# A change to a kernel

A Trainium2 kernel in Tile. Each change is traced through the code before it is run; then its result is given, and at the end why.

## The inputs

From the reference program:

~~~python
D_MODEL = 1024
BATCH = 1
SEQ = 256
DEPTH = 2
N_MIXERS = 2
N_SSM_LAYERS = (DEPTH + 1) // 2
N_ATTN_LAYERS = DEPTH // 2
SSM_WIDTH = D_MODEL
SSM_GROUP = 16
SSM_GROUPS = SSM_WIDTH // SSM_GROUP
SSM_STATE = 64
DT_MIN = 1e-3
DT_MAX = 1e-1
HEAD_DIM = 128
N_HEADS = D_MODEL // HEAD_DIM
ATTN_WIDTH = N_HEADS * HEAD_DIM
ROT_DIM = HEAD_DIM // 4
ROPE_THETA = 500000.0
MOBA_BLOCK = 256
MOBA_TOPK = 3
Q_CHUNK = 128
NORM_EPS = 1e-6
kernel_name = "hybrid_s5_moba_interleaved"
_drawn_inputs = setup_inputs
def setup_inputs(seed: int = 0) -> dict:
    key = jax.random.key(seed)
    ks = jax.random.split(key, 20)
    f32 = jnp.float32
    na, nb = N_SSM_LAYERS, N_ATTN_LAYERS
    G, P, C = SSM_GROUPS, SSM_STATE, SSM_GROUP
    x = jax.random.normal(ks[0], (BATCH, SEQ, D_MODEL), f32)
    norm_g = 1.0 + 0.02 * jax.random.normal(ks[1], (DEPTH, D_MODEL), f32)
    ssm_w_in = jax.random.normal(ks[2], (na, D_MODEL, 2 * SSM_WIDTH), f32) * D_MODEL ** -0.5
    ssm_a_re = -0.5 + 0.01 * jax.random.normal(ks[3], (na, G, P), f32)
    ssm_a_im = (jnp.pi * jnp.arange(P, dtype=f32))[None, None, :] + 0.01 * jax.random.normal(ks[4], (na, G, P), f32)
    ssm_log_dt = jax.random.uniform(ks[5], (na, G), f32, minval=float(np.log(DT_MIN)), maxval=float(np.log(DT_MAX)))
    ssm_b_re = jax.random.normal(ks[6], (na, G, P, C), f32) * (2 * C) ** -0.5
    ssm_b_im = jax.random.normal(ks[7], (na, G, P, C), f32) * (2 * C) ** -0.5
    ssm_c_re = jax.random.normal(ks[8], (na, G, C, P), f32) * P ** -0.5
    ssm_c_im = jax.random.normal(ks[9], (na, G, C, P), f32) * P ** -0.5
    ssm_d = jax.random.normal(ks[10], (na, SSM_WIDTH), f32)
    ssm_w_glu = jax.random.normal(ks[11], (na, SSM_WIDTH, SSM_WIDTH), f32) * SSM_WIDTH ** -0.5
    ssm_b_glu = 0.01 * jax.random.normal(ks[12], (na, SSM_WIDTH), f32)
    ssm_w_out = jax.random.normal(ks[13], (na, SSM_WIDTH, D_MODEL), f32) * SSM_WIDTH ** -0.5
    attn_w_in = jax.random.normal(ks[14], (nb, D_MODEL, 4 * ATTN_WIDTH), f32) * D_MODEL ** -0.5
    attn_q_gain = 1.0 + 0.02 * jax.random.normal(ks[15], (nb, HEAD_DIM), f32)
    attn_k_gain = 1.0 + 0.02 * jax.random.normal(ks[16], (nb, HEAD_DIM), f32)
    attn_w_out = jax.random.normal(ks[17], (nb, ATTN_WIDTH, D_MODEL), f32) * ATTN_WIDTH ** -0.5
    return {"x": x, "norm_g": norm_g, "ssm_w_in": ssm_w_in, "ssm_a_re": ssm_a_re,
            "ssm_a_im": ssm_a_im, "ssm_log_dt": ssm_log_dt, "ssm_b_re": ssm_b_re,
            "ssm_b_im": ssm_b_im, "ssm_c_re": ssm_c_re, "ssm_c_im": ssm_c_im,
            "ssm_d": ssm_d, "ssm_w_glu": ssm_w_glu, "ssm_b_glu": ssm_b_glu,
            "ssm_w_out": ssm_w_out, "attn_w_in": attn_w_in, "attn_q_gain": attn_q_gain,
            "attn_k_gain": attn_k_gain, "attn_w_out": attn_w_out}
def setup_inputs(seed=0):
    import zlib
    import numpy as np
    out = dict(_drawn_inputs(seed))
    spreads = {}
    factors = {'norm_g': 7.234,
     'ssm_a_re': 8.0,
     'ssm_a_im': 3.15,
     'ssm_log_dt': 3.205,
     'ssm_b_re': 4.369,
     'ssm_b_im': 4.462,
     'ssm_c_re': 4.43,
     'ssm_c_im': 4.402,
     'ssm_b_glu': 8.0,
     'attn_q_gain': 8.0,
     'attn_k_gain': 8.0}
    for name, (base, spread) in spreads.items():
        noise = np.random.default_rng([zlib.crc32(name.encode()), seed]).standard_normal(out[name].shape)
        drawn = base * np.exp(spread * noise) if base else spread * noise
        out[name] = __import__('jax').numpy.asarray(drawn.astype(out[name].dtype))
    for name, factor in factors.items():
        out[name] = (out[name] * factor).astype(out[name].dtype)
    return out
~~~

## The kernel

This version passes the check below. Parts that the changes do not touch are left out, as marked.

~~~python
import math
from contextlib import ExitStack, contextmanager
import numpy as np
import concourse.bass as bass
import concourse.tile as tile
from concourse import mybir
from concourse._compat import with_exitstack
import concourse._compat as _compat
def _warn_once_fixed(msg, *args, **kwargs):
    pass
_compat.warn_once_per_call_stack = _warn_once_fixed
_compat.log.warn_once_per_call_stack = _warn_once_fixed
F = mybir.dt.float32
FR = mybir.dt.float32r
I32 = mybir.dt.int32
AF = mybir.ActivationFunctionType
OP = mybir.AluOpType
ADD, SUB, MUL, MAX, MIN = OP.add, OP.subtract, OP.mult, OP.max, OP.min
D = 1024
S = 256
NG, NC, NP = 64, 16, 64
T = 4
M = S // T
H = 8
HD = 128
ROT = 32
EPS = 1e-6
MAGIC = 12582912.0
TWO_PI = float(np.float32(6.2831845))
C_ID, C_PM, C_MK, C_M, C_K, C_CS, C_SG, C_I16, C_RE, C_RU = 0, 128, 192, 320, 384, 388, 516, 518, 534, 536
C_N = 792
def constants():
    c = np.zeros((128, C_N), np.float32)
    c[:, C_ID:C_ID + 128] = np.eye(128)
    for g in range(NG):
        fq, j = divmod(g, 32)
        jp, j2 = divmod(j, 2)
        c[g, C_PM + jp * 4 + fq * 2 + j2] = 1.0
    q, k = np.arange(128)[:, None], np.arange(128)[None, :]
    c[:, C_MK:C_MK + 128] = np.where(k <= q, 0.0, -1e30)
# ... lines 41 to 59 left out
class Program:
    MARK = {"PE": 0, "DVE": 1, "ACT": 2, "POOL": 3, "SP": 4}
    ISSUE = {"SP": 620, "ACT": 650, "POOL": 1050}
    def __init__(self, sbuf, psum, paper):
        self.sbuf, self.psum, self.paper = sbuf, psum, paper
        self.ops, self.seen = [], {}
        self.turn, self.sizes, self.stand, self.last, self.prev, self.users, self.got = {}, {}, {}, {}, {}, {}, {}
        self.open, self.gone, self.log = None, set(), []
    def tile(self, shape, dt=F, name=None, bufs=1, psum=False):
# ... lines 69 to 74 left out
        t = self.paper.dram_tensor(f"{slot}_as_{k}", (128, size), dt).ap()
# ... lines 76 to 84 left out
    def real(self, x):
        if not hasattr(x, "tensor") or x.tensor.name not in self.stand:
            return x
        name = x.tensor.name
        if name not in self.got:
            slot, dt, size, psum = self.stand[name]
            self.got[name] = (self.psum if psum else self.sbuf).tile([128, size], dt, name=slot)
        t = self.got[name]
        y = bass.AP(tensor=t.tensor, offset=x.offset, ap=[list(d) for d in x.ap])
        return y if y.dtype == x.dtype else y.bitcast(x.dtype)
    def engine(self, handle, name):
        prog = self
        class Handle:
            def __getattr__(self, method):
                return lambda *a, **k: prog.add(handle, name, method, a, k)
        return Handle()
    @staticmethod
    def region(x):
        row = int(np.prod(x.tensor.shape[1:]))
        p, f = divmod(int(x.offset), row)
        idx = np.zeros(1, np.int64) + f
        for step, n in list(x.ap)[1:]:
            if step:
                idx = (idx[:, None] + step * np.arange(n)[None, :]).ravel()
        bits = np.zeros(row, np.uint8)
        bits[idx] = 1
        return x.tensor.name, p, p + x.ap[0][1], int.from_bytes(np.packbits(bits).tobytes(), "big")
    def add(self, handle, eng, method, a, k):
        aps = [x for x in a if hasattr(x, "tensor")] + [v for q, v in k.items() if hasattr(v, "tensor") and q not in ("out", "accum_out")]
        outs = [k[q] for q in ("out", "accum_out") if q in k]
        if "out" not in k:
            outs.append(aps.pop(0))
        onchip = lambda x: x.tensor.name in self.stand
        n = lambda x: int(np.prod(x.shape[1:]))
        out = outs[-1]
        psum = any(onchip(x) and self.stand[x.tensor.name][3] for x in aps + outs)
# ... lines 121 to 158 left out
        if eng == "PE":
            rows, m = aps[0].shape[0], n(aps[0])
            cycles = 2 * rows if method == "transpose" else n(aps[1]) * (1 if aps[0].dtype == FR else 4)
            first = int(aps[0].offset) // int(np.prod(aps[0].tensor.shape[1:]))
            op.parts.append((first, rows, max(1, 128 // m), cycles * rows / 128))
            op.columns = sum(w / min(side, sum(q[:2] == (f, r) for q in op.parts)) for f, r, side, w in op.parts)
        if eng == "ACT" and not dma:
            f = a[2] if len(a) > 2 else AF.Copy
            op.table = {AF.Silu: 0, AF.Sin: 0, AF.Gelu_apprx_tanh: 1, AF.Exp: 2}.get(f)
        if dma:
            run = out.ap[-1][1] if len(aps[0].ap) > 1 else 1
            run = min(aps[0].ap[-1][1], out.ap[-1][1]) if aps[0].ap[-1][0] == 1 else 1
            op.nbytes = int(np.prod(out.shape)) * 4 * (1 if run * 4 >= 512 else 2)
        for x, w in [(x, False) for x in aps] + [(x, True) for x in outs]:
            if not onchip(x):
                continue
# ... lines 175 to 196 left out
    def fixed(self):
        self.chain = {}
        yield
        self.chain = None
    @contextmanager
    def group(self):
        self.grouping, self.open = True, None
        yield
        self.grouping, self.open = False, None
    def lag(self, a, b, kind):
        if kind < 0:
            return None
        if a.nbytes:
            return 1000
        if a.eng == b.eng:
            return SAME[a.eng] if kind else 0
        return LAG.get((a.eng, b.eng), 70)
    def lay(self, after, way, forth):
        ops = self.ops
        left, ready = [0] * len(ops), [0.0] * len(ops)
        for row in after:
            for j, _ in row:
                left[j] += 1
        free = {e: 549.0 if e == "SP" else 550.0 for e in self.MARK}
        wait = {e: [o.i for o in ops if o.eng == e and not left[o.i]] for e in self.MARK}
        dma = hwdge = swdge = 0.0
        start, stop = [0.0] * len(ops), [0.0] * len(ops)
        table, columns = None, {}
        for _ in ops:
            t, e = min((max(free[e], min(ready[i] for i in w)), e) for e, w in wait.items() if w)
            able = [i for i in wait[e] if ready[i] <= t]
            i = max(able, key=lambda i: (way[i] - (4000 if ops[i].table not in (None, table) else 0), -i))
            o = ops[i]
            wait[e].remove(i)
# ... lines 231 to 234 left out
            if e == "PE" and forth:
                left_over, at = cost, t
                while left_over > 0:
                    tick = int(at // TICK)
                    pace = 1 if columns.get(tick - 1, 0) >= BUSY else 2
                    part = min(left_over, ((tick + 1) * TICK - at) / pace + 1e-6)
                    columns[tick] = columns.get(tick, 0) + o.columns * part / cost
                    left_over -= part
                    at += part * pace
                cost = at - t
            if o.nbytes and e != "POOL":
# ... lines 246 to 262 left out
    def order(self):
# ... lines 264 to 275 left out
        for _ in range(ROUNDS):
            start, stop = self.lay(succ, way, True)
            if best is None or max(stop) < best[0]:
                best = (max(stop), way)
            self.log.append((max(stop), 0))
            way = self.lay(pred, stop, False)[1]
        way = self.nudged(best[1], NUDGES)
        self.start, stop = self.lay(succ, way, True)
        self.log.append((max(stop), 0))
        return sorted(ops, key=lambda o: (self.start[o.i], o.i))
    def nudged(self, way, seeds):
        way, n = np.array(way), len(self.ops)
        engine = np.array([self.MARK[o.eng] for o in self.ops])
# ... lines 289 to 298 left out
    def emit(self):
        for o in self.order():
            for handle, method, a, k in o.calls:
                getattr(handle, method)(*map(self.real, a), **{q: self.real(v) for q, v in k.items()})
TICK, BUSY = 10240 / 3, 3600
SAME = {"PE": 0, "DVE": 127, "ACT": 140, "POOL": 95, "SP": 0}
LAG = {("ACT", "PE"): 250, ("ACT", "POOL"): 170, ("DVE", "ACT"): 128, ("DVE", "PE"): 230, ("DVE", "POOL"): 155,
       ("PE", "ACT"): 196, ("PE", "DVE"): 196}
ROUNDS = 6
NUDGES = (
)
WARM = 14
POOL_LO = range(8, 18)
ROT_B = (0, 1, 2, 3)
ROT_A, ROT_I, ROT_G = (1, 2, 3), (1, 2, 3), (1, 2, 3)
LATE = 3
NX, NP_, NZ, NT, NS = 3, 2, 3, 2, 3
TURNS = 3
N2 = 2
EV = ()
EV_G = ()
YZ_G = True
YL_G = ()
ADD_G = ()
PB_G = ()
HALVES = False
GLU_K = (0, 4, 1, 5, 2, 6, 3, 7)
@with_exitstack
def body(ctx: ExitStack, tc: tile.TileContext, x, norm_g, w_in1, a_re, a_im, log_dt, b_re, b_im,
# ... lines 328 to 330 left out
    prog = Program(ctx.enter_context(tc.tile_pool(name="sb", bufs=1)),
                   ctx.enter_context(tc.tile_pool(name="psum", bufs=1, space=bass.MemoryType.PSUM)),
                   type(nc)("TRN2", target_bir_lowering=False, num_devices=1))
    V, A, G = prog.engine(nc.vector, "DVE"), prog.engine(nc.scalar, "ACT"), prog.engine(nc.gpsimd, "POOL")
    PE, SP = prog.engine(nc.tensor, "PE"), prog.engine(nc.sync, "SP")
    tile_ = prog.tile
    def ap(t, off, dims):
        return bass.AP(tensor=t.tensor, offset=t.offset + off, ap=[list(d) for d in dims])
    def tt(e, o, a, b, op):
        e.tensor_tensor(out=o, in0=a, in1=b, op=op)
    def stt(e, o, a, s, b, op0, op1):
        e.scalar_tensor_tensor(o, a, s, b, op0=op0, op1=op1)
    def ts(e, o, a, s1, s2=None, op0=MUL, op1=None):
        if op1 is None:
            e.tensor_scalar(o, a, s1, None, op0=op0)
        else:
            e.tensor_scalar(o, a, s1, s2, op0=op0, op1=op1)
    def act(o, i, f=AF.Copy, **k):
        A.activation(o, i, f, **k)
    def bc(a, shape):
        return a.to_broadcast(shape)
    def acc():
        return tile_([128, 512], F, name="acc", bufs=2, psum=True)
    def uz():
        return tile_([128, 512], F, name="uz", bufs=2, psum=True)
    def wide():
        return tile_([128, 1024], F, name="wide", bufs=2, psum=True)
    plan = []
    raw, whl = {}, {}
    def plan_rows(w, width, col0, k):
        plan.append(ap(w, k * 128 * width + col0, [[width, 128], [1, 1024]]))
    def plan_n(w, width, col0):
        plan.append(ap(w, col0, [[width, 128], [128 * width, 8], [1, 128]]))
    def plan_cols(w, width, col0, k):
        plan.append(ap(w, 2 * k * 128 * width + col0, [[width, 128], [128 * width, 2], [1, 512]]))
# ... lines 366 to 382 left out
    AHEAD = 4
    def load_to(n):
        while state["load"] < min(n, len(plan)):
# ... lines 386 to 392 left out
            elif len(src.ap) == 4:
                dst = dst.rearrange("p (k f n) -> p k f n", k=2, f=2)
                for k in range(2):
                    SP.dma_start(dst[:, k], src[:, k])
                continue
            SP.dma_start(dst, src)
    def split_part(i, c0, c1):
        if i not in whl:
            load_to(i + 1)
            own = i < 16 or i % 2
            whl[i] = (tile_([128, 1024], FR, name="zh" if own else "X", bufs=NZ if own else NX),
                      tile_([128, 1024], FR, name="zl" if own else "xp", bufs=NZ if own else NP_))
        hi, lo = (w[:, c0:c1] for w in whl[i])
        act(hi, raw[i][:, c0:c1])
        tt(G if i in POOL_LO else V, lo, raw[i][:, c0:c1], hi.bitcast(F), SUB)
    def split_to(n):
        while state["split"] < min(n, len(plan)):
            i = state["split"]
            state["split"] += 1
            if i == 1:
                for c in (0, 512):
                    split_part(i, c, c + 512)
            elif i:
                split_part(i, 0, 1024)
            load_to(i + AHEAD)
    def mm3(o, lt, rt, start, stop):
        (lh, ll), (rh, rl) = lt, rt
        with prog.group():
            PE.matmul(o, lh, rh, start=start, stop=False)
            PE.matmul(o, lh, rl, start=False, stop=False)
            PE.matmul(o, ll, rh, start=False, stop=stop)
    _n = [0]
    def tmp(n, bufs=1):
        return tile_([128, 1024], F, name=n, bufs=bufs)
    def small(shape, dt=F):
        _n[0] += 1
        return tile_(shape, dt, name=f"s{_n[0]}")
# ... lines 430 to 435 left out
    for q in range(WARM):
        PE.matmul(pw0[:, 0:128], warm, warm, start=True, stop=True)
    nat = tile_([128, 5120], F, name="Y")
    an = nat[:64, 4608:4864].rearrange("p (r d q) -> p r d q", r=2, d=2)
# ... lines 440 to 444 left out
    def x_load(q, i, c0, c1):
        q.dma_start(x8[:, i, c0:c1], ap(x, i * 128 * D + c0, [[D, 128], [1, c1 - c0]]))
    def w_load(i, k):
        src = plan[i]
        if i not in raw:
            raw[i] = tile_([128, 1024], F, name="wr", bufs=AHEAD)
            state["load"] = i + 1
        SP.dma_start(raw[i].rearrange("p (k f n) -> p k f n", k=2, f=2)[:, k], src[:, k])
    G.dma_start(vn, ap(norm_g, 0, [[128, 16], [1, 128]]))
    with prog.fixed():
        w_load(0, 0)
        A.dma_start(cst[:, :C_PM], consts[:, :C_PM])
        x_load(SP, 0, 0, 256)
        x_load(A, 1, 0, 256)
        w_load(0, 1)
        x_load(SP, 0, 256, 512)
        x_load(SP, 1, 256, 512)
        w_load(1, 0)
        w_load(1, 1)
        x_load(SP, 0, 512, 1024)
        x_load(SP, 1, 512, 1024)
        SP.dma_start(cst[:, C_PM:], consts[:, C_PM:])
        bn = nat[:64, 0:3072].rearrange("p (r q c) -> p r q c", r=3, c=16)
        cn = nat[:, 3072:4608].rearrange("p (b r q) -> p b r q", b=8, r=3)
        for r, w in enumerate((b_re, b_im, b_re)):
            if r < 2:
                load_to(min(3 + r, AHEAD))
            SP.dma_start(bn[:, r].rearrange("p q c -> p (q c)"), ap(w, 0, [[1024, 64], [1, 1024]]))
        for r, w in enumerate((c_re, c_im, c_re)):
            SP.dma_start(cn[:, :, r], ap(w, 0, [[64, 128], [8192, 8], [1, 64]]))
    G.dma_start(ldn, ap(log_dt, 0, [[1, 64], [1, 1]]))
    for r, w in enumerate((a_re, a_im)):
# ... lines 477 to 480 left out
    for ct in range(4):
        j2, f = divmod(ct, 2)
        G.dma_start(dk[32 * ct + 16:32 * ct + 32], ap(d_skip, 512 * f + 16 * j2, [[1, 16], [32, 16]]))
    ident = cst[:, C_ID:C_ID + 128]
    perm = cst[:64, C_PM:C_PM + 64]
    mask = cst[:, C_MK:C_MK + 128]
    sgn, nsgn = cst[:, C_SG:C_SG + 1], cst[:, C_SG + 1:C_SG + 2]
    def rstd(ss, n, both=False):
        w = ss.shape[-1]
        ms = small([128, w])
        ts(V, ms, ss, 1.0 / n, EPS, MUL, ADD)
        r = small([128, w])
        G.tensor_tensor(out=r, in0=ms, in1=bc(mhalf, [128, w]), op=OP.pow)
        return (ms, r) if both else r
# ... lines 495 to 500 left out
    def x_turn8(k):
        p = wide() if k in (0, 1, 3, 5, 7) else px[0]
        px[0] = p
        p = p[:, S * (k % 2):S * (k % 2) + S]
        with prog.group():
            for i in range(2):
                PE.transpose(p[:, 128 * i:128 * i + 128], x8[:, i, 128 * k:128 * k + 128], ident)
        pm = p.rearrange("p (m s) -> p s m", s=4)
        hv, lv = (xx[:, k].rearrange("p (s m) -> p s m", s=4) for xx in (xh, xl))
        act(hv, pm, AF.Copy, scale=vec[:, k:k + 1])
        stt(V, lv, pm, vec[:, k:k + 1], hv.bitcast(F), MUL, SUB)
    px = [None]
    with prog.fixed():
        split_part(0, 0, 512)
        x_turn8(0)
# ... lines 516 to 525 left out
    ss1 = small([128, 2])
    junk = tmp("t2", N2)
    for i in range(2):
        A.activation(junk, x8[:, i], AF.Square, accum_out=ss1[:, i:i + 1])
# ... lines 530 to 535 left out
    V.tensor_copy(rum, pv0[:, 8:10])
    sa, sb, sx = tmp("t1", 2), tmp("t2", N2), tmp("X", NX)
    def cut(t, o, *dims):
        n = int(np.prod(dims))
        v = t[:, o:o + n]
        if len(dims) == 2:
            return v.rearrange("p (a b) -> p a b", a=dims[0])
        if len(dims) == 3:
            return v.rearrange("p (a b c) -> p a b c", a=dims[0], b=dims[1])
        return v
    lx, n1, n2, r1, r2, p1, dt, th, num, den, dn, iv, nr = (cut(sa, 64 * q, 64) for q in range(13))
    ts(V, lx, pt[:, 128:192], -87.0, 88.0, MAX, MIN)
    L = small([128, 2, 64])
    ts(V, n1, lx, 1.0 / math.log(2.0), MAGIC, MUL, ADD)
    act(L.rearrange("p a b -> p (a b)"), pt[:, 0:128])
    ts(V, n2, n1, MAGIC, op0=SUB)
# ... lines 552 to 560 left out
    LD = cut(sa, 832, 2, 64)
    tt(V, LD, L, bc(dt[:, None, :], [128, 2, 64]), MUL)
    act(th, LD[:, 0], AF.Tanh, scale=0.5)
    tau = small([128, 64])
    ts(V, tau, LD[:, 1], 1.0 / (2.0 * math.pi))
    an2 = cut(sb, 0, 2, 4, 64)
    kv = cst[:, C_K:C_K + 4]
    tt(V, an2[:, 1], bc(tau[:, None, :], [128, 4, 64]), bc(kv[:, :, None], [128, 4, 64]), MUL)
    ts(V, an2[:, 0], an2[:, 1], 0.25, op0=ADD)
    ar = cut(sx, 0, 2, 4, 64)
    ts(V, ar, an2, MAGIC, MAGIC, ADD, SUB)
    tt(V, an2, an2, ar, SUB)
    act(ar, an2, AF.Sin, scale=TWO_PI)
    ts(V, den, th, -1.0, 1.0, MUL, ADD)
    V.reciprocal(num, den)
    mg = small([128, 4, 64])
    stt(V, mg[:, 3], th, 1.0, num, ADD, MUL)
    tt(V, mg[:, 2], mg[:, 3], mg[:, 3], MUL)
    tt(V, mg[:, 0:2], mg[:, 2:4], bc(mg[:, 2:3], [128, 2, 64]), MUL)
    apw = small([128, 2, 4, 64])
    tt(V, apw, ar, bc(mg[:, None], [128, 2, 4, 64]), MUL)
    sq = cut(sx, 512, 2, 64)
    tt(V, sq, L, L, MUL)
    tt(V, dn, sq[:, 0], sq[:, 1], ADD)
    V.reciprocal(iv, dn)
    ts(V, nr, apw[:, 0, 3], -1.0, op0=ADD)
# ... lines 587 to 594 left out
    m1, m2 = cut(sb, 512, 2, 3, 64), cut(sx, 0, 2, 3, 64)
    for ri, m in ((0, m1), (1, m2)):
        tt(V, m, apw[:, :, 1:4], bc(ax[:, ri, 3][:, None, None, :], [128, 2, 3, 64]), MUL)
    tt(V, ax[:, 0, 0:3], m1[:, 0], m2[:, 1], SUB)
    tt(V, ax[:, 1, 0:3], m1[:, 1], m2[:, 0], ADD)
    bt = tile_([128, 2, 64, 16], F, name="BW")
    ct_ = tile_([128, 2, 64, 16], F, name="yT")
    bst, bsw, cst_, csw = bt[:, 0], bt[:, 1], ct_[:, 0], ct_[:, 1]
    def b_turn():
        for d, r in ((bst, 0), (bsw, 1)):
            p = wide()
            pv = p.rearrange("p (c i) -> p c i", c=16)
            for c in range(16):
                PE.transpose(pv[:, c], bn[:, r:r + 2, :, c].rearrange("p r q -> p (r q)"), perm)
            act(d, pv.rearrange("p c i -> p i c"), AF.Copy, scale=(1.0 if r == 0 else sgn))
    def c_turn():
        for d, r in ((cst_, 0), (csw, 1)):
            p = wide()
            for b in range(8):
                PE.transpose(p[:, 128 * b:128 * b + 128], cn[:, b, r:r + 2].rearrange("p r q -> p (r q)"), ident)
            pv = p.rearrange("p (f jp j c) -> p jp f j c", f=2, j=2, c=16)
            dv = d.rearrange("p (jp f j) c -> p jp f (j c)", f=2, j=2)
            for f in range(2):
                act(dv[:, :, f], pv[:, :, f].rearrange("p jp j c -> p jp (j c)"), AF.Copy, scale=(nsgn if r == 0 else 1.0))
    XT = {}
    X = {}
    def x_table(b):
        i = slice(16 * b, 16 * b + 16)
        sh = [128, 16, 4, 16]
        t, X[b] = tmp("tb", NT), tmp("X", NX)
        v = lambda t: t.rearrange("p (i s c) -> p i s c", i=16, s=4)
        aw = lambda ri: bc(ax[:, ri, :, i].rearrange("p s i -> p i s")[:, :, :, None], sh)
        tt(V, v(X[b]), aw(0), bc(bst[:, i][:, :, None, :], sh), MUL)
        tt(G, v(t), aw(1), bc(bsw[:, i][:, :, None, :], sh), MUL)
        tt(G if b in ADD_G else V, X[b], X[b], t, ADD)
    def x_turn(b):
        XT[b] = tile_([128, 8, 128], F, name="xp", bufs=NP_)
        for h in range(2):
            p = acc()
            for q in range(4):
                o = 512 * h + 128 * q
                PE.transpose(p[:, 128 * q:128 * q + 128], X[b][:, o:o + 128], ident)
            act(XT[b][:, 4 * h:4 * h + 4].rearrange("p a b -> p (a b)"), p)
    dm = small([128, 16, 16])
    tt(G, dm, bc(dk[:, :, None], [128, 16, 16]), bc(cst[:, C_I16:C_I16 + 16][:, None, :], [128, 16, 16]), MUL)
    UA = {}
    def u_step(hf, k):
        if k == 0:
            UA[hf] = [uz(), uz()]
        n = 4 * hf + k // 2
        split_to(n + 2)
        wh, wl = (w[:, 512 * (k % 2):512 * (k % 2) + 512] for w in whl[n])
        for e in range(2):
            lh, ll = (xx[:, k, 128 * e:128 * e + 128] for xx in (xh, xl))
            mm3(UA[hf][e], (lh, ll), (wh, wl), k == 0, k == 7)
    U = tile_([128, 16, 128], F, name="U2")
    def u_turn(hf):
        um = tile_([128, 16, 4, 16], F, name="um")
        far, near = (tile_([128, 1024], F, name="st", bufs=NS) for _ in range(2))
        for e in range(2):
            act(far[:, 512 * e:512 * e + 512], UA[hf][e], AF.Copy, scale=rum[:, e:e + 1])
        for q in range(2):
            for f in range(2):
                SP.dma_start(near.rearrange("p (e q x) -> p q e x", e=2, q=2)[64 * f:64 * f + 64, q],
                             far.rearrange("p (e f x) -> p f e x", e=2, f=2)[64 * q:64 * q + 64, f])
        act(um, near.rearrange("p (s j c) -> p j s c", s=4, c=16))
        for b in range(2):
            p = acc()
            for q in range(4):
                j = 8 * b + 2 * q
                PE.transpose(p[:, 128 * q:128 * q + 128], um[:, j:j + 2].rearrange("p j s c -> p (j s c)"), ident)
            jp = 8 * hf + 4 * b
            act(U[:, jp:jp + 4].rearrange("p a b -> p (a b)"), p)
    turns = {}
    a4 = small([128, 32])
    quarter = small([128, 1])
    G.memset(quarter, TWO_PI / 4)
    t4 = small([128, 32])
    def rotations(q):
        sh = [128, 8, M]
        mv = cst[:, C_M:C_M + M]
        EC, ES = turns[q] = [tile_(sh, F, name=n, bufs=TURNS) for n in ("EC", "ES")]
        if q in ROT_A:
            for j in range(8):
                act(ES[:, j], mv, AF.Copy, scale=t4[:, 8 * q + j:8 * q + j + 1])
        else:
            tt(G, ES, bc(t4[:, 8 * q:8 * q + 8][:, :, None], sh), bc(mv[:, None, :], sh), MUL)
        turn = tile_(sh, F, name="ys", bufs=2)
        if q in ROT_I:
            act(turn, ES, AF.Copy, bias=MAGIC)
            if q in ROT_G:
                act(turn, turn, AF.Copy, bias=-MAGIC)
                tt(G, ES, turn, ES, SUB)
            else:
                stt(V, ES, turn, MAGIC, ES, SUB, SUB)
        else:
            ts(V, turn, ES, MAGIC, MAGIC, ADD, SUB)
            tt(G if q in ROT_G else V, ES, turn, ES, SUB)
        if q in ROT_B:
            act(EC, ES, AF.Abs)
        else:
            ts(V, EC, ES, 0.0, op0=OP.abs_max)
        act(EC, EC, AF.Sin, scale=-TWO_PI, bias=quarter)
        act(ES, ES, AF.Sin, scale=-TWO_PI)
    for h in range(2):
        ln = slice(64 * h, 64 * h + 64)
        act(t4[ln], tau[ln].rearrange("p (x j) -> p x j", j=2)[:, :, h], AF.Copy, scale=4.0)
        act(a4[ln], mg[ln, 0].rearrange("p (x j) -> p x j", j=2)[:, :, h])
    def y_table(b):
        i = slice(16 * b, 16 * b + 16)
        sh = [128, 16, 4, 16]
        t, y = tmp("tb", NT), Y[:, i, 4:0:-1]
        v = lambda t: t.rearrange("p (i s c) -> p i s c", i=16, s=4)
        aw = lambda ri: bc(apw[:, ri, :, i].rearrange("p s i -> p i s")[:, :, :, None], sh)
        act(Y[:, i, 0], cst_[:, i])
        tt(V, y, aw(0), bc(cst_[:, i][:, :, None, :], sh), MUL)
        tt(G, v(t), aw(1), bc(csw[:, i][:, :, None, :], sh), MUL)
        tt(G if b + 4 in ADD_G else V, y, y, v(t), SUB)
    def k_table(b):
        p = acc()
        for jl in range(4):
            with prog.group():
              for f in range(2):
                for j2 in range(2):
                    i = jl * 4 + f * 2 + j2
                    ct = 2 * j2 + f
                    xv = X[b].rearrange("p (i x) -> p i x", i=16)
                    PE.matmul(p[32 * ct:32 * ct + 32, 64 * jl:64 * jl + 64], xv[:, i, 32:64],
                              Y[:, 16 * b + i, 0:4].rearrange("p k c -> p (k c)"), start=True, stop=True)
        pv = p[:, 0:256].rearrange("p (j k) -> p j k", j=4)
        x = slice(4 * b, 4 * b + 4)
        act(KS[:, x, 16:64], pv[:, :, 16:64])
        tt(V, KS[:, x, 0:16], pv[:, :, 0:16], dm[:, x], ADD)
    vts = {}
    def ssm_in(b):
        p = wide()
        for ri in range(2):
            for jl in range(4):
                for f in range(2):
                  with prog.group():
                    for j2 in range(2):
                        r = (ri + j2) % 2
                        o = 512 * r + (jl * 2 + f) * 64
                        rows = slice(64 * j2, 64 * j2 + 64)
                        PE.matmul(p[rows, o:o + 64], XT[b][rows, 2 * jl + f, 64 * r:64 * r + 64],
                                  U[rows, 4 * b + jl, 64 * f:64 * f + 64], start=True, stop=True)
        vts[b] = p
    PSTS = {}
    def rotate(b):
        ec, es = (t.rearrange("p a b -> p (a b)") for t in turns[b])
        dz = tile_([128, 8, M], F, name="D0", bufs=2)
        act(dz, bc(a4[:, 8 * b:8 * b + 8][:, :, None], [128, 8, M]))
        A.activation(dz[:, :, 0:1], dz[:, :, 0:1], AF.Copy, scale=0.0)
        d0 = dz.rearrange("p a b -> p (a b)")
        sh = [128, 2, 512]
        v = lambda t: t.rearrange("p (r x) -> p r x", r=2)
        q = v(vts[b])
        t1, t2, t3 = tmp("t1", 2), tmp("t2", N2), tmp("t3")
        if b in EV:
            act(t3, vts[b])
            q = v(t3)
        tt(V, v(t1), q, bc(ec[:, None, :], sh), MUL)
        tt(G if b in EV_G else V, v(t2), q[:, ::-1], bc(es[:, None, :], sh), MUL)
        tt(V, v(t1)[:, 0], v(t1)[:, 0], v(t2)[:, 0], ADD)
        tt(V, v(t1)[:, 1], v(t1)[:, 1], v(t2)[:, 1], SUB)
        for ri in range(2):
            V.tensor_tensor_scan(v(t2)[:, ri], d0, v(t1)[:, ri], 0.0, op0=MUL, op1=ADD)
        tt(V, v(t1), v(t2), bc(ec[:, None, :], sh), MUL)
        tt(G, v(t3), v(t2)[:, ::-1], bc(es[:, None, :], sh), MUL)
        pb = t2
        G.memset(pb.rearrange("p (g m) -> p g m", m=M)[:, :, 0:1], 0.0)
        m4 = lambda t: t.rearrange("p (r g m) -> p r g m", r=2, m=M)
        tt(G if b in PB_G else V, m4(pb)[:, 0, :, 1:], m4(t1)[:, 0, :, :M - 1], m4(t3)[:, 0, :, :M - 1], SUB)
        tt(G if b in PB_G else V, m4(pb)[:, 1, :, 1:], m4(t1)[:, 1, :, :M - 1], m4(t3)[:, 1, :, :M - 1], ADD)
        st = tile_([128, 4, 2, 128], F, name="st", bufs=NS)
        for j2 in range(2):
            for ri in range(2):
                SP.dma_start(st[64 * ri:64 * ri + 64, :, j2],
                                  v(pb)[64 * j2:64 * j2 + 64, ri].rearrange("p (a x) -> p a x", a=4))
        PSTS[b] = st
    yT = None
    def ssm_out(b):
        p = wide()
        for j2 in range(2):
            rows = slice(64 * j2, 64 * j2 + 64)
            for jl in range(4):
                jp = 4 * b + jl
                with prog.group():
                  for part in range(2):
                    for f in range(2):
                        o = p[64 * f:64 * f + 64, j2 * 512 + jl * 64:j2 * 512 + jl * 64 + 64]
                        if part == 0:
                            lt, rt = U[rows, jp, 64 * f:64 * f + 64], W[rows, 2 * jp + f]
                        else:
                            lt = PSTS[b][:, jl, j2, 64 * f:64 * f + 64]
                            rt = Y[:, jp * 4 + f * 2 + j2, 1:5].rearrange("p k c -> p (k c)")
                        PE.matmul(o, lt, rt, start=(part == 0), stop=(part == 1))
        ys = tile_([128, 4, 8, 16], F, name="ys", bufs=2)
        for j2 in range(2):
            act(ys[:, :, j2::2], p[:, 512 * j2:512 * j2 + 256].rearrange("p (j t c) -> p t j c", j=4, t=4))
        q = acc()
        for t in range(4):
            PE.transpose(q[:, 128 * t:128 * t + 128], ys[:, t].rearrange("p j c -> p (j c)"), ident)
        for f in range(2):
            n = 4 * f + b
            act(yT[:, n].rearrange("p (m t) -> p t m", t=4),
                q.rearrange("p (t f m) -> p t f m", t=4, f=2)[:, :, f], AF.Gelu_apprx_tanh)
    def w_table(hf):
        Wv = W.rearrange("p (jp f) x -> p jp f x", f=2)
        jp = slice(8 * hf, 8 * hf + 8)
        for s in range(4):
            for ct in range(4):
                j2, f = divmod(ct, 2)
                n = (4 - s) * 16
                SP.dma_start(Wv[64 * j2 + 16 * s:64 * j2 + 16 * s + 16, jp, f, 16 * s:64],
                                  KS[32 * ct + 16:32 * ct + 32, jp, 0:n])
    zz = tile_([128, 8, S], F, name="zz")
    def z_pair(m):
        p = uz()
        for n in (2 * m, 2 * m + 1):
            split_to(8 + n + 2)
            hi, lo = whl[8 + n]
            for k in range(8):
                o = slice(128 * k, 128 * k + 128)
                mm3(p[:, S * (n % 2):S * (n % 2) + S], (hi[:, o], lo[:, o]), (xh[:, k], xl[:, k]), k == 0, k == 7)
        zv = zz[:, 2 * m:2 * m + 2].rearrange("p a b -> p (a b)")
        tt(V, zz[:, 2 * m:2 * m + 2].rearrange("p a (m s) -> p a s m", s=4), p.rearrange("p (a s m) -> p a s m", a=2, s=4),
           bc(rrow.rearrange("p (m s) -> p s m", s=4)[:, None], [128, 2, 4, 64]), MUL)
        act(zv, zv, AF.Silu)
    b_turn()
    pr = acc()
    for i in range(2):
        PE.transpose(pr[:, 128 * i:128 * i + 128], bc(rs1[:, i:i + 1], [128, 128]), ident)
    rrow = tile_([128, S], F, name="rrow")
    act(rrow, pr[:, :S])
    for k in range(8):
        u_step(0, k)
    u_turn(0)
    for k in range(8):
        u_step(1, k)
    u_turn(1)
    c_turn()
    Y = tile_([128, 64, 5, 16], F, name="Y")
    KS = tile_([128, 16, 64], F, name="um")
    for b in range(4):
        x_table(b)
        x_turn(b)
        y_table(b)
        k_table(b)
        if b == 3:
            W = tile_([128, 32, 64], F, name="BW")
            G.memset(W, 0.0)
            for h in range(2):
                w_table(h)
            yT = tile_([128, 8, S], F, name="yT")
            ssm_out(0)
        rotations(b)
        ssm_in(b)
        rotate(b)
        z_pair(b)
    for b in range(1, 4):
        ssm_out(b)
    yh = tile_([128, 8, S], FR, name="ah")
    yl = tile_([128, 8, S], FR, name="al")
    for b in range(4):
        for n in (b, 4 + b):
            act(yh[:, n], yT[:, n])
            tt(G if b in YL_G else V, yl[:, n], yT[:, n], yh[:, n].bitcast(F), SUB)
    for n in range(8):
        if YZ_G:
            tt(G, yT[:, n], yT[:, n], zz[:, n], MUL)
        else:
            stt(V, yT[:, n], yT[:, n], 0.5, zz[:, n], MUL, MUL)
    late = tile_([128, 5120], F, name="Y")
    h1 = late[:, 2048:4096].rearrange("p (i d) -> p i d", i=2)
    for i in range(2):
        SP.dma_start(h1[:, i], ap(x, i * 128 * D, [[D, 128], [1, D]]))
    gts = {}
    hb = tile_([128, 8], F, name="hb")
    ts(V, hb, vec[:, 16:24], 0.5)
    def glu_tile(n):
        p = (uz, wide)[n % 2]()
        split_to(16 + n + 2)
        hi, lo = whl[16 + n]
        for k in GLU_K:
            o = slice(128 * k, 128 * k + 128)
            mm3(p[:, :S], (hi[:, o], lo[:, o]), (yh[:, k], yl[:, k]), k == GLU_K[0], k == GLU_K[-1])
        tg = tile_([128, 1024], F, name="st", bufs=NS)[:, :S]
        act(tg, p[:, :S], AF.Tanh, scale=0.5, bias=hb[:, n:n + 1])
        split_gated(n, tg, 1.0, yT[:, n], ADD, 0.5 if YZ_G else 1.0)
    def split_gated(n, a, s, b, op0, w=1.0):
        gt = tile_([128, 512], F, name="D0", bufs=2)[:, :S]
        stt(V, gt, a, s, b, op0, MUL)
        if n == 0:
            gts["h"] = tile_([128, 8, S], FR, name="U2")
            gts["l"] = tile_([128, 8, S], FR, name="BW")
        gh, gl = gts["h"][:, n], gts["l"][:, n]
# ... lines 892 to 894 left out
        else:
            act(gh, gt, AF.Copy, scale=w)
            stt(V, gl, gt, w, gh.bitcast(F), MUL, SUB)
        gts[n] = (gh, gl)
    def out_step(n, base, acc_, c, i, c0, c1):
        hi, lo = whl[base + n]
        gh, gl = gts[n]
        t, cs = slice(128 * i, 128 * i + 128), slice(512 * c + c0, 512 * c + c1)
        mm3(acc_, (gh[:, t], gl[:, t]), (hi[:, cs], lo[:, cs]), n == 0, n == 7)
    def out_product(base, halves):
# ... lines 905 to 909 left out
        for n in range(8 - LATE):
            split_to(base + n + 2)
            for part in parts:
                out_step(n, base, *part)
        for part in parts:
            for n in range(8 - LATE, 8):
                split_to(min(base + n + 2, base + 8))
                out_step(n, base, *part)
            yield part
    for n in range(8):
        glu_tile(n)
    ss2 = tile_([128, 5], F, name="ss2")
    jk = tmp("t2", N2)[:, :512]
    hh = tile_([128, 8, S], FR, name="ah")
    hl = tile_([128, 8, S], FR, name="al")
    for j, (oa, c, i, lo, hi) in enumerate(out_product(24, HALVES)):
# ... lines 926 to 928 left out
        if i:
            for n in range(4 * c + lo // 128, 4 * c + hi // 128):
                if n % 2 == 0:
                    p2 = wide()
                p = p2[:, S * (n % 2):S * (n % 2) + S]
                with prog.group():
                    for j in range(2):
                        PE.transpose(p[:, 128 * j:128 * j + 128], h1[:, j, 128 * n:128 * n + 128], ident)
                if n % 2:
                    for m in (n - 1, n):
                        g, p = vec[:, 8 + m:9 + m], p2[:, S * (m % 2):S * (m % 2) + S]
                        act(hh[:, m], p, AF.Copy, scale=g)
                        stt(V, hl[:, m], p, g, hh[:, m].bitcast(F), MUL, SUB)
    ssum = tile_([128, 2], F, name="ssum")
    tt(V, ssum, ss2[:, 0:2], ss2[:, 2:4], ADD)
    if HALVES:
        tt(V, ssum[:, 1:2], ssum[:, 1:2], ss2[:, 4:5], ADD)
    ms2, rs2 = rstd(ssum, D, True)
    em = tile_([128, 2], F, name="em")
    ts(V, em, ms2, EPS)
    qkg = tile_([128, 2, 32], F, name="qkg")
    gcol = tile_([128, 2], F, name="gcol")
    for r, g in enumerate((q_gain, k_gain)):
        SP.dma_start(qkg[:, r], ap(g, 0, [[0, 128], [1, 32]]))
        SP.dma_start(gcol[:, r:r + 1], ap(g, 0, [[1, 128], [1, 1]]))
    G.memset(gcol[0:32], 1.0)
    rt = tile_([128, 2, 2, 2, 32], F, name="rt")
    for r in range(2):
        g = qkg[:, r]
        for i in range(2):
            cs = cst[:, C_CS + 64 * i:C_CS + 64 * i + 64]
            tt(V, rt[:, r, i, 0], cs[:, 0:32], g, MUL)
            gv = g.rearrange("p (a b) -> p a b", a=2)[:, ::-1]
            tt(V, rt[:, r, i, 1].rearrange("p (a b) -> p a b", a=2),
               cs[:, 32:64].rearrange("p (a b) -> p a b", a=2), gv, MUL)
    QT = tile_([128, H, 128], F, name="yT")
    KT = tile_([128, H, 128], F, name="zz")
    VV = tmp("tb", NT)
    def chunk(ci, base):
        ps = [(acc, uz)[ci % 2]() for _ in range(2)]
        for k in range(8):
            if k % 2 == 0:
                split_to(base + k // 2 + 2)
            hi, lo = whl[base + k // 2]
            cs = slice((k % 2) * 512, (k % 2) * 512 + 512)
            for i in range(2):
                t = slice(128 * i, 128 * i + 128)
                mm3(ps[i], (hh[:, k, t], hl[:, k, t]), (hi[:, cs], lo[:, cs]), k == 0, k == 7)
        return ps
    QP, KP, VP = {}, {}, {}
    def pair(shape, *names, bufs=1):
        return [tile_(shape, FR, name=n, bufs=bufs) for n in names]
    def parts(hl, x, p, g):
        hi, lo = (t[x] for t in hl)
        act(hi, p, AF.Copy, scale=g)
        stt(V, lo, p, g, hi.bitcast(F), MUL, SUB)
    def qk_chunk(ps, r, half, dst):
        if r:
            KP[half] = pair([128, 4, S], *(("U2", "BW"), ("um", "t3"))[half])
        else:
            QP[half] = pair([128, 4, 128], "EC", "ES", bufs=TURNS)
        for i in range(2):
# ... lines 991 to 1000 left out
            tt(V, n, pv, bc(rr[:, :, None], [128, 4, HD]), MUL)
            sh = [128, 4, 32]
            ra, rb = small_t(sh), small_t(sh)
            tt(V, ra, n[:, :, 0:32], bc(rt[:, r, i, 0][:, None, :], sh), MUL)
            sh2 = [128, 4, 2, 16]
            for a in range(2):
                tt(V, rb[:, :, 16 * a:16 * a + 16], n[:, :, 16 - 16 * a:32 - 16 * a],
                   bc(rt[:, r, i, 1, 16 * a:16 * a + 16][:, None, :], [128, 4, 16]), MUL)
            tt(V, n[:, :, 0:32], ra, rb, ADD)
            p = wide()
# ... lines 1011 to 1013 left out
            if i == 0:
                act(dst[:, 4 * half:4 * half + 4], p, AF.Copy, scale=g)
            if r:
                parts(KP[half], np.s_[:, :, 128 * i:128 * i + 128], p, g)
# ... lines 1018 to 1020 left out
    def small_t(shape):
        _m[0] += 1
        return tile_(shape, F, name="sm" + "_".join(map(str, shape[1:])), bufs=4)
    OT = late[:, :2048].rearrange("p (h s) -> p h s", h=H)
    def head(h):
        sc = wide()
        half, hq = divmod(h, 4)
        PE.matmul(sc[:, 0:128], QT[:, h], KT[:, h], start=True, stop=True)
        mm3(sc[:, 128:384], [t[:, hq] for t in QP[half]], [t[:, hq] for t in KP[half]], True, True)
        s = tile_([128, 1024], F, name="t1", bufs=2)[:, :384].rearrange("p (a b) -> p a b", a=3)
        sv = sc[:, 0:384].rearrange("p (b k) -> p b k", b=3)
        tt(V, s[:, 0:3:2], sv[:, 0:3:2], bc(mask[:, None, :], [128, 2, 128]), ADD)
# ... lines 1033 to 1038 left out
        sm = small_t([128, 2])
        A.activation(s[:, 0], s[:, 0], AF.Exp, bias=nm[:, 0:1], scale=HD ** -0.5, accum_out=sm[:, 0:1])
        A.activation(s[:, 1:3], s[:, 1:3], AF.Exp, bias=nm[:, 1:2], scale=HD ** -0.5, accum_out=sm[:, 1:2])
        iv_ = small_t([128, 2])
        V.reciprocal(iv_, sm)
# ... lines 1044 to 1046 left out
        for b in range(3):
            PE.transpose(p[:, 128 * b:128 * b + 128], s[:, b], ident)
        pt_ = tmp("t2", N2)[:, :128]
        act(pt_, p[:, 256:384])
        pp = pair([128, 512], "ys", bufs=2)[0]
# ... lines 1052 to 1054 left out
        o = p[:, 512:768]
        vs = slice(128 * hq, 128 * hq + 128)
        mm3(o, [t[:, vs] for t in VP[half]], (ph, pl), True, False)
        PE.matmul(o[:, 128:256], VV[:, 128 * h:128 * h + 128], pt_, start=False, stop=True)
        act(OT[:, h], o)
    for half in range(2):
# ... lines 1061 to 1065 left out
        parts(VP[half], np.s_[:], ps[0], rs2[:, 0:1])
        act(VV[:, 512 * half:512 * half + 512], ps[1], AF.Copy, scale=rs2[:, 1:2])
        for h in range(4):
            head(4 * half + h)
# ... lines 1070 to 1074 left out
    for n in range(8):
# ... lines 1076 to 1078 left out
        for k in range(8):
            o = slice(128 * k, 128 * k + 128)
            mm3(p[:, :S], (hi[:, o], lo[:, o]), (hh[:, k], hl[:, k]), k == 0, k == 7)
        z2 = tmp("t2", N2)[:, :S]
        tt(V, z2, p[:, :S], rrow, MUL)
        tg = tile_([128, 1024], F, name="st", bufs=NS)[:, :S]
        act(tg, z2, AF.Tanh, scale=0.5)
        stt(V, z2, tg, 1.0, z2, ADD, MUL)
        split_gated(n, OT[:, n], 0.5, z2, MUL)
    for oa, c, i, lo, hi in out_product(64, True):
        hv = h1[:, i, 512 * c + lo:512 * c + hi]
        tt(V, hv, oa, hv, ADD)
        (SP if i else A).dma_start(ap(out, i * 128 * D + 512 * c + lo, [[D, 128], [1, hi - lo]]), hv)
    prog.emit()
_INS = ["x", "norm_g", "ssm_w_in", "ssm_a_re", "ssm_a_im", "ssm_log_dt", "ssm_b_re", "ssm_b_im",
        "ssm_c_re", "ssm_c_im", "ssm_d", "ssm_w_glu", "ssm_b_glu", "ssm_w_out",
        "attn_w_in", "attn_q_gain", "attn_k_gain", "attn_w_out"]
def kernel(**inputs):
# ... lines 1097 to 1100 left out
    for name in _INS:
        a = np.ascontiguousarray(inputs[name])
        arrays[f"in_{name}_dram"] = a
        args.append(nc.dram_tensor(f"in_{name}_dram", a.shape, mybir.dt.from_np(a.dtype), kind="ExternalInput").ap())
    c = constants()
    arrays["consts_dram"] = c
    args.append(nc.dram_tensor("consts_dram", c.shape, F, kind="ExternalInput").ap())
    args.append(nc.dram_tensor("out_0_dram", (1, S, D), F, kind="ExternalOutput").ap())
    with tile.TileContext(nc) as tc:
        body(tc, *args)
    r = _run(nc, [arrays], core_ids=[0])
    return r.results[0]["out_0_dram"]
~~~

## The check

Each version is built for the chip and then run in the instruction-level simulator with its race detector on. The run must end, and the outputs must be finite and agree with the reference within bounds. A version can fail by a data race, a semaphore race, a deadlock, NaN or inf, wrong values, a read of memory that it has not written, or a refusal by the build. The simulator fills memory that was never written with NaN and refuses most reads of bytes that still belong to an earlier tile. Tile gives a tile its slot at its first write; tiles of one tag take their slots in the order in which the code first writes them, while other ready work may be reordered; a deadlock over slots is found when the kernel is built.

## Change 1, to the kernel above

~~~diff
--- before.py
+++ after.py
@@ -698,8 +698,11 @@
         act(ES, ES, AF.Sin, scale=-TWO_PI)
     for h in range(2):
         ln = slice(64 * h, 64 * h + 64)
-        act(t4[ln], tau[ln].rearrange("p (x j) -> p x j", j=2)[:, :, h], AF.Copy, scale=4.0)
-        act(a4[ln], mg[ln, 0].rearrange("p (x j) -> p x j", j=2)[:, :, h])
+        of = lambda t: t.rearrange("p (b l f j) -> p f b j l", l=4, f=2, j=2)[:, h]
+        to = lambda t: t[ln].rearrange("p (b j l) -> p b j l", j=2, l=4)
+        for bb in range(4):
+            act(to(t4)[:, bb], of(tau[ln])[:, bb], AF.Copy, scale=4.0)
+            act(to(a4)[:, bb], of(mg[ln, 0])[:, bb])
     def y_table(b):
         i = slice(16 * b, 16 * b + 16)
         sh = [128, 16, 4, 16]
@@ -730,14 +733,14 @@
         p = wide()
         for ri in range(2):
             for jl in range(4):
-                for f in range(2):
-                  with prog.group():
+                with prog.group():
                     for j2 in range(2):
-                        r = (ri + j2) % 2
-                        o = 512 * r + (jl * 2 + f) * 64
-                        rows = slice(64 * j2, 64 * j2 + 64)
-                        PE.matmul(p[rows, o:o + 64], XT[b][rows, 2 * jl + f, 64 * r:64 * r + 64],
-                                  U[rows, 4 * b + jl, 64 * f:64 * f + 64], start=True, stop=True)
+                        for f in range(2):
+                            r = (ri + j2) % 2
+                            o = 512 * j2 + 256 * r + 64 * jl
+                            rows = slice(64 * j2, 64 * j2 + 64)
+                            PE.matmul(p[64 * f:64 * f + 64, o:o + 64], XT[b][rows, 2 * jl + f, 64 * r:64 * r + 64],
+                                      U[rows, 4 * b + jl, 64 * f:64 * f + 64], start=True, stop=True)
         vts[b] = p
     PSTS = {}
     def rotate(b):
@@ -746,15 +749,14 @@
         act(dz, bc(a4[:, 8 * b:8 * b + 8][:, :, None], [128, 8, M]))
         A.activation(dz[:, :, 0:1], dz[:, :, 0:1], AF.Copy, scale=0.0)
         d0 = dz.rearrange("p a b -> p (a b)")
-        sh = [128, 2, 512]
+        sh, sq = [128, 2, 512], [128, 2, 2, 256]
         v = lambda t: t.rearrange("p (r x) -> p r x", r=2)
-        q = v(vts[b])
+        w = lambda t: t.rearrange("p (r j x) -> p r j x", r=2, j=2)
+        q = vts[b].rearrange("p (j r x) -> p r j x", j=2, r=2)
+        eq = lambda t: bc(t.rearrange("p (j x) -> p j x", j=2)[:, None], sq)
         t1, t2, t3 = tmp("t1", 2), tmp("t2", N2), tmp("t3")
-        if b in EV:
-            act(t3, vts[b])
-            q = v(t3)
-        tt(V, v(t1), q, bc(ec[:, None, :], sh), MUL)
-        tt(G if b in EV_G else V, v(t2), q[:, ::-1], bc(es[:, None, :], sh), MUL)
+        tt(V, w(t1), q, eq(ec), MUL)
+        tt(V, w(t2), q[:, ::-1], eq(es), MUL)
         tt(V, v(t1)[:, 0], v(t1)[:, 0], v(t2)[:, 0], ADD)
         tt(V, v(t1)[:, 1], v(t1)[:, 1], v(t2)[:, 1], SUB)
         for ri in range(2):
@@ -766,29 +768,28 @@
         m4 = lambda t: t.rearrange("p (r g m) -> p r g m", r=2, m=M)
         tt(G if b in PB_G else V, m4(pb)[:, 0, :, 1:], m4(t1)[:, 0, :, :M - 1], m4(t3)[:, 0, :, :M - 1], SUB)
         tt(G if b in PB_G else V, m4(pb)[:, 1, :, 1:], m4(t1)[:, 1, :, :M - 1], m4(t3)[:, 1, :, :M - 1], ADD)
-        st = tile_([128, 4, 2, 128], F, name="st", bufs=NS)
-        for j2 in range(2):
+        st = tile_([128, 2, 512], F, name="st", bufs=NS)
+        for f in range(2):
             for ri in range(2):
-                SP.dma_start(st[64 * ri:64 * ri + 64, :, j2],
-                                  v(pb)[64 * j2:64 * j2 + 64, ri].rearrange("p (a x) -> p a x", a=4))
+                SP.dma_start(st[64 * ri:64 * ri + 64, f], v(pb)[64 * f:64 * f + 64, ri])
         PSTS[b] = st
     yT = None
     def ssm_out(b):
         p = wide()
-        for j2 in range(2):
-            rows = slice(64 * j2, 64 * j2 + 64)
-            for jl in range(4):
-                jp = 4 * b + jl
-                with prog.group():
-                  for part in range(2):
-                    for f in range(2):
-                        o = p[64 * f:64 * f + 64, j2 * 512 + jl * 64:j2 * 512 + jl * 64 + 64]
-                        if part == 0:
-                            lt, rt = U[rows, jp, 64 * f:64 * f + 64], W[rows, 2 * jp + f]
-                        else:
-                            lt = PSTS[b][:, jl, j2, 64 * f:64 * f + 64]
-                            rt = Y[:, jp * 4 + f * 2 + j2, 1:5].rearrange("p k c -> p (k c)")
-                        PE.matmul(o, lt, rt, start=(part == 0), stop=(part == 1))
+        for jl in range(4):
+            jp = 4 * b + jl
+            with prog.group():
+                for part in range(2):
+                    for j2 in range(2):
+                        rows = slice(64 * j2, 64 * j2 + 64)
+                        for f in range(2):
+                            o = p[64 * f:64 * f + 64, j2 * 512 + jl * 64:j2 * 512 + jl * 64 + 64]
+                            if part == 0:
+                                lt, rt = U[rows, jp, 64 * f:64 * f + 64], W[rows, 2 * jp + f]
+                            else:
+                                lt = PSTS[b][:, f, 256 * j2 + 64 * jl:256 * j2 + 64 * jl + 64]
+                                rt = Y[:, jp * 4 + f * 2 + j2, 1:5].rearrange("p k c -> p (k c)")
+                            PE.matmul(o, lt, rt, start=(part == 0), stop=(part == 1))
         ys = tile_([128, 4, 8, 16], F, name="ys", bufs=2)
         for j2 in range(2):
             act(ys[:, :, j2::2], p[:, 512 * j2:512 * j2 + 256].rearrange("p (j t c) -> p t j c", j=4, t=4))
~~~

### Trace

1. The hunks, in order.
- Hunk 1: the fill of `t4` and `a4` ([128, 32], SBUF) becomes four ScalarE copies per half from `tau` and `mg[:, 0]`, with a new column order (b, j, l) and `f` chosen by the partition half.
- Hunk 2: `ssm_in` groups four matmuls. The output partitions follow `f`, and the column offset in the `wide` PSUM tile is `512*j2 + 256*r + 64*jl`.
- Hunk 3: `rotate` views `vts[b]` as (j r x) permuted to (r j x) and writes `t1` and `t2` as (r j x). The `EV` branch is dropped.
- Hunk 4: `st` becomes [128, 2, 512] (tag "st"), and its four DMAs are indexed by `f` and `ri`. `ssm_out` loops over `jl` outside and holds `part`, `j2`, `f` in one group.

2. Source index of `tau`. The `Y` index is `jp*4 + f*2 + j2` with `jp = 4b + jl`, so column i = 16b + 4jl + 2f + j2. The old code split i as (x, j) with h = j2, giving x = 8b + 2jl + f, which matched the old `ssm_in` with partitions following j2 and column (jl*2+f)*64. The new `of` splits 64 as "(b l f j)" with l=4, f=2, j=2, so b=4 and i = 16b + 4l + 2f + j, the same index. `[:, h]` picks f = h and leaves shape [64, 4, 2, 4] in order (b, j, l).

3. Destination of hunk 1. `to` gives [64, 4, 2, 4] with column 8b + 4j + l.
- h=0, bb=0: columns 0..7 take i = 0, 4, 8, 12, 1, 5, 9, 13.
- h=1, bb=2: columns 16..23 take 34, 38, 42, 46, 35, 39, 43, 47.
- h=1, bb=3: columns 24..31 take 50, 54, 58, 62, 51, 55, 59, 63.

All 128 × 32 entries are written before `rotations` and `rotate` read them. Both operands are fp32 SBUF and start on the same partition, 0 or 64. Does partition half h hold valid values for f = h? The old code read columns of `tau[ln]` from both halves, and `x_table` uses all 64 columns on all 128 partitions with (r, q) on the partition axis. `an` carries a duplicate axis `d=2`, so the halves hold the same state index. The line that forms `pt` is left out.

4. `ssm_in` coverage. o = 512*j2 + 256*r + 64*jl.
- ri=0, jl=0: j2=0 gives r=0, o=0; j2=1 gives r=1, o=768.
- ri=0, jl=3: o=192 and o=960.
- ri=1, jl=0: j2=0 gives r=1, o=256; j2=1 gives r=0, o=512.
- ri=1, jl=3: o=448 and o=704.

With both values of f, 16 column blocks × 2 partition halves fill [128, 1024] exactly once. The operands for a given (jl, f, j2, r) are unchanged from the old code. Only the destination moves.

5. PSUM banks in `ssm_in`. The Trainium skill, "PSUM — Partial Sum Buffer", states that different row tiles may not write one bank at the same time, while column tiles may. Row tile j2=0 (rows 0..63) writes columns 0..511, bank 0. Row tile j2=1 (rows 64..127) writes columns 512..1023, bank 1. This holds for every ri and jl, so no bank of this tile sees two row tiles. The two f values are column tiles on disjoint partitions. For j2=0, f=1 the inputs start at partition 0 and the output at 64; that page's tiling rule places rows and columns independently, and `ssm_out` part 0 has this pairing in its printed lines. Every matmul has `start=True, stop=True`. Clearing bits leaves data in place and nothing accumulates, so the values survive.

6. `rotate` layout. PSUM columns are (j, r, x) with x = 64*jl + m, 256 long. `q` is [128, r, j, 256]. `ec` is flat (a, m) with a = 4*j2 + jl by step 3, so offset = 256*j2 + 64*jl + m, and `eq` splits it as (j, x) correctly, broadcast over r. `w(t1)` puts r at stride 512 and j at stride 256, so `v(t1)[:, r]` has offset 256*j2 + 64*jl + m. That agrees with flat `ec`, `es` and `d0`, whose `a4` columns share the order. `q[:, ::-1]` reverses r, now with step −256 from offset 256; for j=1 it reads 768..1023 then 512..767, inside the tile. Each operand has three free dims, as in `x_table` with `sh = [128, 16, 4, 16]`. Each instruction has one PSUM input, on VectorE. `EV` and `EV_G` are empty, so the removed branch never ran and no wait goes with it. The local names `sq` and `w` shadow nothing that `rotate` uses later.

7. Scan and shift. `dz[:, :, 0:1]` is zeroed for each of 8 groups of M = 64, and `m4` uses g = 8 groups per r. Both are independent of which state group sits in slot a.

8. `st`. Size is 2 × 512 = 1024 fp32 per partition, equal to the old 4 × 2 × 128 and to the other "st" tiles. The DMA moves `pb` partitions 64f..64f+63, half ri, to `st` partitions 64ri..64ri+63, slot f. The four (f, ri) pairs write all of `st`. Both sides take partitions from dim 0 and a contiguous run of 512. In `ssm_out`, `lt = PSTS[b][:, f, 256*j2 + 64*jl : +64]` is the state of group (jl, f, j2) with (ri, p) on 128 partitions. `rt` is `Y[:, jp*4 + f*2 + j2]`, the same group. For jl=3, j2=1 the slice is 448..511, in range.

9. Accumulation in `ssm_out`. Does a `start` clear the bits of an open group? By the same page, a first matmul clears the bank only on the quadrants it writes. In one group the four starts hit four distinct zones:
- bank 0, partitions 0..63
- bank 0, partitions 64..127
- bank 1, partitions 0..63
- bank 1, partitions 64..127

None overlaps another. The four part-1 matmuls then add onto set bits. The next jl starts only after the group, since `prog.group()` keeps its calls in one op and `emit` issues `o.calls` in sequence; matmuls complete in program order. How `add` merges calls is partly left out.

10. Row tiles in `ssm_out`. Bank 0 receives the 64-row tile at rows 0..63 and then the full 128-row matmul. Bank 1 receives rows 64..127 and then the full one. A full-row matmul uses every row group, so it is not a disjoint tile running beside a half tile. In bank 1 the sequence across trips is half, half, full, full, with the other bank's matmuls between them. No bank gets both half tiles within this `wide` tile. Across `wide` tiles, reuse of a slot passes through the ScalarE or VectorE readers and the tile release.

11. Slots and scheduling. The tags, `bufs` values and the order of `tile_` calls are unchanged. The merged `ssm_out` group needs `W`, `U`, `Y` and all four `st` DMAs, all written earlier in the code. `NUDGES` is empty, so the changed op count indexes nothing. The cost code `op.parts` affects only order. The added ScalarE copies write disjoint columns, and Tile supplies their waits on `tau` and `mg`.

12. Weighing. The index order agrees from `t4` and `a4` through `ssm_in`, `rotate` and `st` to `ssm_out`, and every read is of written bytes. The riskiest new access is the set of four open accumulation groups in `ssm_out`, closed by `o = p[64 * f:64 * f + 64, j2 * 512 + jl * 64:...]`, which gives each start its own bank and quadrants. Next is the reversed four-dim PSUM read `q[:, ::-1]`, which stays in bounds. A remaining risk is a changed emit order meeting a slot cycle, which the printed lines do not show. The forecast is a pass.

Verdict before the run: it passes the check (chance of passing: 85 in 100).

### Result

The version passed the check.

## Why change 1 passed

A near version failed with a data race:

~~~text
PsumBankConflict: PSUM bank conflict (core 0): PE WRITE(wide_1_626) and the earlier PE WRITE(wide_1_626) both use PSUM bank 5, partitions 0-31, and nothing orders them: the earlier instruction is PE instruction #246 and engine PE is only synchronized with PE instructions through #231. PSUM collision: two Tensor Engine matmuls from different row tiles (stationary operands at SBUF partitions 64 and 0, tiling mode 64x64) write the same PSUM bank quadrant (partitions 0-63 and 0-63) without ordering. The PE array runs different row tiles of one tiling mode concurrently; on trn2 this is NRT error 1004 (PSUM_COLLISION) at 4 or more fp32 columns per matmul and silently wrong sums at 1-2 columns.
[cut]
~~~

From that version to this one (the hunks that bear on the fault; 4 others are left out):

~~~diff
--- before.py
+++ after.py
@@ -736,5 +738,5 @@
                         for f in range(2):
                             r = (ri + j2) % 2
-                            o = 512 * r + (jl * 2 + j2) * 64
+                            o = 512 * j2 + 256 * r + 64 * jl
                             rows = slice(64 * j2, 64 * j2 + 64)
                             PE.matmul(p[64 * f:64 * f + 64, o:o + 64], XT[b][rows, 2 * jl + f, 64 * r:64 * r + 64],
~~~

Once `f` sets the output partitions in `ssm_in`, both row tiles (`rows = slice(64 * j2, 64 * j2 + 64)`) write the same quadrants, so with nothing ordering them only the bank can separate them. The rule comes from the Trainium skill, "PSUM — Partial Sum Buffer": different row tiles of one tiling mode must not write one bank and quadrant unordered. The message agrees with it.

The near version had `o = 512 * r + (jl * 2 + j2) * 64` with `r = (ri + j2) % 2`. For jl=0, f=0, bank offset 512 is written by j2=1 at ri=0 (o=576) and by j2=0 at ri=1 (o=512), both on partitions 0-63. Columns 0..511 mix the row tiles in the same way (o=0 by j2=0 at ri=0, o=64 by j2=1 at ri=1). The message reports a pair of this kind in `wide_1_626`, bank 5, stationary operands at partitions 64 and 0, but does not show which one. No reader stands between them.

The passing line `o = 512 * j2 + 256 * r + 64 * jl` gives j2=0 columns 0..511 and j2=1 columns 512..1023, so each bank sees one row tile. The original kernel used a similar `512 * r` offset, but `p[rows, o:o + 64]` kept each row tile on its own quadrants. The (b, j, l) order of `t4` and `a4`, the view `q` and the `PSTS[b]` slice follow the new layout. Behaviour on a chip: not run.

The trace in hindsight. The forecast was right. Step 5 decided it: columns 0..511 for j2=0 and 512..1023 for j2=1. Step 1 undercounts hunk 1: each half has eight ScalarE copies, four for `t4` and four for `a4`. Step 5's "that page's tiling rule" is on the Trainium skill's "TensorE: Matmul & The Clock Gate" page. Step 12 ranked the `ssm_out` groups riskiest; the near run points to the `ssm_in` offset. Step 3 rested on the left-out `pt` line and step 9 on the partly left-out `add`. Step 10's claim about full-row matmuls was an inference; the message limits the conflict to one tiling mode. The pass settles these for the simulator only, and the slot-cycle doubt of step 12 at the build.

To carry over. When a change moves matmul outputs so that two row tiles of one tiling mode write the same PSUM partitions with nothing ordering them, compute the bank of every output over all loop trips, not only within one group, and check that each bank and quadrant of the tile sees one row tile of that mode.
